# A change to a kernel

A Trainium2 kernel in raw Bass. Each change is traced through the code before it is run; then its result is given, and at the end why.

## The inputs

From the reference program:

~~~python
D_MODEL = 1024
BATCH = 1
SEQ = 512
DEPTH = 1
GLA_HEADS = 4
GLA_DK = D_MODEL // 2 // GLA_HEADS
GLA_DV = D_MODEL // GLA_HEADS
GLA_QK_W = GLA_HEADS * GLA_DK
GLA_V_W = GLA_HEADS * GLA_DV
GLA_GATE_RANK = 16
GLA_GATE_NORMALIZER = 16.0
GLA_LOG_GATE_MIN = -0.5
GLA_CHUNK = 64
SWA_HEADS = 8
SWA_KV_HEADS = 2
SWA_HEAD_DIM = 128
SWA_Q_W = SWA_HEADS * SWA_HEAD_DIM
SWA_KV_W = SWA_KV_HEADS * SWA_HEAD_DIM
SWA_WINDOW = 128
SWA_BLOCK = 128
ROPE_THETA = 10000.0
D_FF = -(-8 * D_MODEL // (3 * 256)) * 256
NORM_EPS = 1e-6
IN_SPLITS = (GLA_QK_W, GLA_QK_W, GLA_V_W, GLA_V_W, GLA_GATE_RANK, GLA_GATE_RANK,
             SWA_Q_W, SWA_KV_W, SWA_KV_W, D_MODEL, D_MODEL)
D_IN = sum(IN_SPLITS)
MEM_LEN = 256
DA_HEADS = 8
DA_HEAD_DIM = 64
DA_QK = DA_HEADS * 2 * DA_HEAD_DIM
DA_V = DA_HEADS * 2 * DA_HEAD_DIM
Q_BLOCK = 128
SSD_EXPAND = 2
SSD_INNER = SSD_EXPAND * D_MODEL
SSD_HEAD_DIM = 64
SSD_HEADS = SSD_INNER // SSD_HEAD_DIM
SSD_GROUPS = 4
SSD_STATE = 128
def setup_inputs(seed=0):
    out = dict(first_inputs(seed))
    for name, value in second_inputs(seed + 1).items():
        if name != "x":
            out[name + "_2"] = value
    return out
def setup_inputs(seed=0):
    import zlib
    import numpy as np
    out = dict(_drawn_inputs(seed))
    spreads = {}
    factors = {'gla_gate_bias_fwd': 8.0,
     'gla_gate_bias_bwd': 8.0,
     'gla_out_norm_g': 5.75,
     'swa_q_norm_g': 8.0,
     'swa_k_norm_g': 8.0,
     'swa_sinks': 8.0,
     'norm_ffn_g': 2.925,
     'ffn1_pre_g_2': 4.055,
     'ffn1_post_g_2': 5.74,
     'mix_pre_g_2': 2.84,
     'mix_post_g_2': 4.493,
     'b_gate_2': 8.0,
     'da_lambda_q1_2': 4.701,
     'da_lambda_k1_2': 8.0,
     'da_subln_g_2': 20.886,
     'ssd_conv_b_2': 4.117,
     'ssd_norm_g_2': 15.7,
     'xa_pre_g_2': 5.467,
     'xa_post_g_2': 25.931,
     'mem_norm_g_2': 3.531,
     'ffn2_pre_g_2': 40.06,
     'ffn2_post_g_2': 200.0,
     'ssd_D_2': 8.0}
    for name, (base, spread) in spreads.items():
        noise = np.random.default_rng([zlib.crc32(name.encode()), seed]).standard_normal(out[name].shape)
        drawn = base * np.exp(spread * noise) if base else spread * noise
        out[name] = __import__('jax').numpy.asarray(drawn.astype(out[name].dtype))
    for name, factor in factors.items():
        out[name] = (out[name] * factor).astype(out[name].dtype)
    return out
~~~

## The kernel

This version passes the check below. Parts that the changes do not touch are left out, as marked.

~~~python
from collections import namedtuple
from contextlib import ExitStack
import numpy as np
import concourse.bass as bass
from concourse import mybir
F32 = mybir.dt.float32
F32R = mybir.dt.float32r
ACT = mybir.ActivationFunctionType
ALU = mybir.AluOpType
AX = mybir.AxisListType.X
P = 128
S = 512
D = 1024
KC = D // P
EPS = 1e-6
SUBLN_EPS = 1e-5
EXP_LN_SET = "natural_log_exp_and_others"
# ... lines 18 to 24 left out
SSD_GROUPS, SSD_HEADS, SSD_P, SSD_STATE = 4, 32, 64, 128
XA_HEADS, XA_HD, MEM = 4, 256, 256
NT = S // P
# ... lines 28 to 31 left out
    cols, at = {}, 0
# ... lines 33 to 42 left out
        cols[name] = (at, n)
# ... lines 44 to 48 left out
def alloc(nc, ctx, c):
    def sb(name, shape, dt=F32):
        return ctx.enter_context(nc.sbuf_tensor(name, shape, dt))
# ... lines 52 to 55 left out
    c.raw = sb("w_raw", [P, 2, KC * P])
    c.w_hi = sb("w_hi", [P, 2, KC * P], F32R)
    c.w_lo = sb("w_lo", [P, 2, KC * P], F32R)
# ... lines 59 to 63 left out
    c.acc = [ctx.enter_context(nc.psum_tensor(f"acc{i}", [P, S], F32)) for i in range(2)]
    c.loaded = [[ctx.enter_context(nc.semaphore(f"w_loaded{i}_{h}")) for h in range(2)] for i in range(2)]
    c.hi_done = ctx.enter_context(nc.semaphore("w_hi_done"))
    c.lo_done = ctx.enter_context(nc.semaphore("w_lo_done"))
    c.used = ctx.enter_context(nc.semaphore("w_used"))
    c.acc_free = [ctx.enter_context(nc.semaphore(f"acc_free{i}")) for i in range(2)]
    c.stages = 0
    c.unit = 0
# ... lines 72 to 80 left out
def unit_halves(chunks):
    half = (chunks + 1) // 2
    return (0, slice(0, half * P)), (1, slice(half * P, chunks * P))
def load_unit(c, sp, slot, chunks, src, free=None, old=KC):
    for h, cols in unit_halves(chunks):
# ... lines 86 to 90 left out
def stream_loads(c, sp, stream, following, after=None):
# ... lines 92 to 106 left out
def split_hi(c, act, i, k, last=False):
# ... lines 108 to 112 left out
    for h, cols in unit_halves(chunks):
        act.wait_ge(c.loaded[k % 2][h], (c.unit // 2 + i * (n // 2) + k // 2 + 2) * 16)
        c.nc.scalar.activation(c.w_hi[:, k % 2, cols], c.raw[:, k % 2, cols], ACT.Copy).then_inc(c.hi_done, 1)
def split_lo(c, dve, i, k, last=False):
# ... lines 117 to 120 left out
    for h, cols in unit_halves(chunks):
# ... lines 122 to 124 left out
def wait_tile(c, eng, i, k):
    eng.wait_ge(c.used, c.unit + i * c.stream.n + k + 1)
def multiply_tile(c, pe, i, k0, t, parts, cols=slice(0, S), norm=None, between=None, keep=False):
# ... lines 128 to 152 left out
def wait_evacuated(c, eng, i, t):
    eng.wait_ge(c.acc_free[t % 2], c.tile // 2 + i * (c.stream.tiles // 2) + t // 2 + 2)
# ... lines 155 to 181 left out
    sem = lambda name: held.enter_context(c.nc.semaphore(tag + name))
# ... lines 183 to 185 left out
        phase = (stream, following, c.unit, c.tile)
        with ExitStack() as own:
            built = build(c, Scope(block, own), phase, *args)
        c.unit, c.tile = phase[2] + stream.rounds * stream.n, phase[3] + stream.rounds * stream.tiles
# ... lines 190 to 193 left out
    c.stream, c.following, c.unit, c.tile = phase
class MemoryNorm:
    def __init__(self, c, ctx, gain, source, hi, lo):
        sb, ps, sem = local(c, ctx)
# ... lines 198 to 200 left out
        self.loaded, self.squared, self.added, self.total, self.log_done, self.rstd_done, self.normed, self.hi_done, self.lo_done = (
            sem("mem_in"), sem("mem_squared"), sem("mem_added"), sem("mem_total"), sem("mem_log"), sem("mem_rstd"),
            sem("mem_normed"), sem("mem_hi"), sem("mem_lo"))
# ... lines 204 to 239 left out
        sem, sb = local(c, ctx)[2], local(c, room)[0]
# ... lines 241 to 243 left out
        self.hi_done, self.lo_done = sem("h_hi"), sem("h_lo")
# ... lines 245 to 283 left out
    def __init__(self, c, ctx, total, firsts, cols, slots, places=None, spots=None):
        sb, ps, sem = local(c, ctx)
        self.spots = spots
        self.c, self.total, self.firsts, self.slots, self.cols = c, total, firsts, slots, cols
# ... lines 288 to 311 left out
        sb, ps, sem = local(c, ctx)
        self.c, self.lam, self.bank = c, sb("lam", [P, LINE]), bank
        self.products, self.summed, self.exped, self.steps = sem("products"), sem("lam_sum"), sem("lam_exp"), sem("lam")
# ... lines 315 to 322 left out
    def exponentials(self, act):
        act.wait_ge(self.summed, 1)
        act.activation(self.lam[:, 4:6], self.bank[:, 0:2], ACT.Exp).then_inc(self.exped, 1)
# ... lines 326 to 333 left out
    phases, unit, tile = [], c.unit, c.tile
    for n, s in enumerate(order):
        phases.append((s, order[n + 1] if n + 1 < len(order) else following, unit, tile))
        unit, tile = unit + s.rounds * s.n, tile + s.rounds * s.tiles
    out_phase, up_phases, down_phase, last_phase = phases[0], phases[1::2], phases[2], phases[4]
    c.unit, c.tile = unit, tile
    sem, sb = local(c, ctx)[2], local(c, room)[0]
    root = LateRoot(c, ctx, room, banks[5])
    t = sb("gate_silu", [P, 2 * S])
    gate, silu = t[:, 0:S], t[:, S:2 * S]
# ... lines 344 to 346 left out
    gate_done, silu_done, up_done, hid_done, hid_hi_done, hid_lo_done = (
        sem("gate"), sem("silu"), sem("up"), sem("hid"), sem("hid_hi"), sem("hid_lo"))
# ... lines 349 to 353 left out
    mean_y, log_y, rooted_y, log_x, rooted_x, t_done, x_done, h_hi_done, h_lo_done, x_squared, x_added, x_squares_used = (
        sem("mean_y"), sem("log_y"), sem("root_y"), sem("log_x"), sem("root_x"), sem("t"), sem("x_halves"),
        sem("h_hi_halves"), sem("h_lo_halves"), sem("x_squared"), sem("x_added"), sem("x_squares_used"))
# ... lines 357 to 371 left out
        cols = HALVES[m]
# ... lines 373 to 415 left out
        for phase in phases:
# ... lines 417 to 444 left out
        for n, (_, cols) in enumerate(LAST):
# ... lines 446 to 493 left out
        for n, (row, cols) in enumerate(LAST):
# ... lines 495 to 556 left out
        for n, (row, cols) in enumerate(LAST):
# ... lines 558 to 584 left out
def front_programs(c, ctx, phase, inputs, gate_inputs, y_hi, y_lo):
    sb, ps, sem = local(c, ctx)
    x_in, small_in, ones_in, ident_in = inputs
    w_lr, up_in, keep_in, masks_in = gate_inputs
    H = GLA_HEADS
    v_tok, scores = sb("v_tok", [P, NT, 2 * P]), sb("scores", [P, NT, P])
    state, q_dec = sb("state", [P, 2, 3, 2 * P]), sb("q_dec", [P, 2, S])
    gate, sq, rstd, y = sb("gate", [P, 2, S]), sb("sq", [P, 2, S]), sb("rstd", [P, S]), sb("y", [P, 2, S])
# ... lines 593 to 601 left out
    X_PARTS = [(0, 1), (1, 2), (2, 4), (4, 6), (6, 8)]
# ... lines 603 to 610 left out
    low_done, lr_done, z_done, clamped, softplus, gated, cum_done = (
        sem("low"), sem("lr"), sem("z"), sem("clamped"), sem("softplus"), sem("gate_scaled"), sem("cum"))
    gate_raw, gate_done = sem("gate_raw"), sem("gate")
# ... lines 614 to 634 left out
    def sync(sp):
        enter(c, phase)
        def load_x(n):
            part = slice(*X_PARTS[n])
# ... lines 639 to 656 left out
    def tensor(pe):
        enter(c, phase)
        raw = [(y_hi, y_lo)]
        h = [(c.h_hi, c.h_lo)]
        def unit(i, u):
            multiply_tile(c, pe, 0, 6 * i + u, 6 * i + u, raw if i == 0 else h,
                          norm=Ready(h_lo_done, 0) if (i, u) == (1, 0) else None)
# ... lines 664 to 680 left out
        def mean_square():
# ... lines 682 to 726 left out
        def outputs(i):
            pe.wait_ge(masked, i + 1)
            pe.wait_ge(states, 6 * i + 6)
            for e in range(2):
                dv = slice(e * P, (e + 1) * P)
                for t in range(NT):
                    at = slice(t * P, (t + 1) * P)
                    inter = ([(0, t - 1)] if t > 0 else []) + ([(1, 2 - t)] if t < 3 else [])
                    pe.matmul(b[e][:, at], v_tok[:, t, dv], scores[:, t, :], start=True, stop=False)
                    for n, (d, s) in enumerate(inter):
                        mm = pe.matmul(b[e][:, at], state[:, d, s, dv], q_dec[:, d, at],
                                       start=False, stop=n == len(inter) - 1)
                mm.then_inc(out_done, 1)
# ... lines 740 to 750 left out
        multiply_tile(c, pe, 0, 1, 1, raw, between=lambda chunk: mean_square() if chunk == 2 else None)
# ... lines 752 to 789 left out
    def scalar(act):
# ... lines 791 to 809 left out
        def h_split(k):
            act.wait_ge(normed_done, k + 1)
            act.activation(c.h_hi[:, k, :], NORMED[k % 4], ACT.Copy).then_inc(h_hi_done, 1)
# ... lines 813 to 818 left out
        def exponentials(i):
            act.wait_ge(cum_done, 2 * (i + 1))
            if i > 0:
                act.wait_ge(states, 6 * i)
            for d in range(2):
                act.activation(decay[:, d, :], cum[:, i % 2, d, :], ACT.Exp).then_inc(exps, 1)
                act.activation(grow[:, d, :], cum[:, i % 2, d, :], ACT.Exp, scale=-1.0).then_inc(exps, 1)
        def value(i, e):
# ... lines 827 to 876 left out
        exponentials(0)
        h_split(3)
        h_split(4)
        split_hi(c, act, 0, 3)
# ... lines 881 to 894 stand in the diff
            wait_tile(c, act, 0, 6 * i)
            act.activation(q[:], c.acc[0][:], ACT.Copy, scale=float(GLA_DK) ** -0.5).then_inc(c.acc_free[0], 1)
            split_hi(c, act, 0, 6 * i)
            exponentials(i)
            wait_tile(c, act, 0, 6 * i + 1)
            act.activation(k_[:], c.acc[1][:], ACT.Copy).then_inc(c.acc_free[1], 1)
# ... lines 901 to 923 left out
    def vector(dve):
# ... lines 925 to 951 left out
        def h_split(k):
            dve.wait_ge(h_hi_done, k + 1)
            dve.tensor_tensor(c.h_lo[:, k, :], NORMED[k % 4], c.h_hi[:, k, :].bitcast(F32),
                              ALU.subtract).then_inc(h_lo_done, 1)
# ... lines 956 to 1103 left out
    last = (lambda pe: output_squares(pe, H - 1), lambda act: y_split_hi(act, H - 1), lambda dve: y_split_lo(dve, H - 1), y_lo_done)
    return Programs(sync, tensor, scalar, vector, None), last
class Attention:
    def __init__(self, c, ctx, keys, maps, dv, scale, bias, turns=2, places=None, banks=None):
        sb, ps, sem = local(c, ctx)
# ... lines 1109 to 1118 left out
            places = ([[sb(f"s{par}_{m}", [P, at * P]) for m in range(maps)] for par in range(2)], sb("pt", [P, at, P]))
        self.s, self.pt = places
        small = lambda name: sb(name, [P, 2, LINE // 2])[:, :, 0:self.n]
        self.ntop, self.den, self.rec = small("ntop"), small("den"), small("rec")
        self.turns = turns
# ... lines 1124 to 1128 left out
        self.turned, self.pt_done, self.outs, self.y_free = (
            sem("turned"), sem("pt"), sem("outs"), sem("y_free"))
# ... lines 1131 to 1161 left out
    def exponentials(self, act, g, par):
        for n in range(NT):
            count = self.keys[n][1] * P
            for m in range(self.maps):
                j = n * self.maps + m
                act.wait_ge(self.read, g * self.n + j + 3)
                s = self.s[par][m][:, self.at[n] * P:self.at[n] * P + count]
                act.activation(s, s, ACT.Exp, bias=self.ntop[:, par, j:j + 1], scale=-1.0,
                               accum_out=self.den[:, par, j:j + 1]).then_inc(self.exped, 1)
# ... lines 1171 to 1180 left out
    def take_transposes(self, act, g):
        act.wait_ge(self.outs, (g + 1) * self.dv)
        for n in range(NT):
            act.wait_ge(self.turned, 2 * NT + g * NT + n + 1)
            count = self.keys[n][1]
            act.activation(self.pt[:, self.at[n]:self.at[n] + count, :], self.turn[n % self.turns][:, 0:count * P],
                           ACT.Copy).then_inc(self.pt_done, 1)
    def outputs(self, pe, g, v_tok):
        pe.wait_ge(self.pt_done, self.turns + (g + 1) * NT)
        pe.wait_ge(self.y_free, (g + 1) * self.dv)
        for e in range(self.dv):
            for n in range(NT):
                first, count = self.keys[n]
                for a in range(count):
                    mm = pe.matmul(self.out[e][:, n * P:(n + 1) * P], v_tok(first + a, e), self.pt[:, self.at[n] + a, :],
                                   start=a == 0, stop=a == count - 1)
            mm.then_inc(self.outs, 1)
class GatedTiles:
    def __init__(self, c, ctx, y, out):
        sb, ps, sem = local(c, ctx)
# ... lines 1201 to 1220 left out
    def sigmoid(self, act, g):
        act.wait_ge(self.args, g + 1)
        act.activation(self.sig[:], self.sig[:], ACT.Exp).then_inc(self.done, 1)
# ... lines 1224 to 1231 left out
def swa_programs(c, ctx, phase, y_hi, y_lo, tables, y_gla, part, linear):
    sb, ps, sem = local(c, ctx)
    bias, cos, sin = sb("bias", [P, 3 * P]), sb("cos", [P, S]), sb("sin", [P, S])
    keys = swa_keys()
    att = Attention(c, ctx, keys, 1, 1, float(SWA_HD) ** -0.5,
                    lambda n: bias[:, (keys[n][0] - n + 1) * P:(keys[n][0] - n + 1 + keys[n][1]) * P])
    gated = GatedTiles(c, ctx, y_gla, part)
# ... lines 1239 to 1241 left out
    v, v_tok, sink_exp = sb("v", [P, S]), sb("v_tok", [P, NT, P]), sb("sink_exp", [P, 2, NT])
# ... lines 1243 to 1245 left out
        sem("tables"), sem("squared"), sem("total"), sem("log"), sem("rstd"), sem("normed"),
        sem("roped"), sem("mixed_free"))
    v_turned, v_done, sink_done, hi_done, chain, sinks_in = (
# ... lines 1249 to 1379 left out
    def vector(dve):
# ... lines 1381 to 1384 left out
        def body(i, last):
# ... lines 1386 to 1403 left out
            def weights(j):
                g, par = SWA_GRP * i + j, j % 2
                dve.wait_ge(att.exped, (g + 1) * NT)
                dve.wait_ge(sink_done, g + 1)
                chained(dve.tensor_tensor(att.den[:, par, :], att.den[:, par, :], sink_exp[:, par, :], ALU.add))
                chained(dve.reciprocal(att.rec[:, par, :], att.den[:, par, :]))
                for q in range(NT):
                    s = att.s[par][0][:, att.at[q] * P:(att.at[q] + keys[q][1]) * P]
                    dve.tensor_scalar(s, s, att.rec[:, par, q:q + 1], None, ALU.mult).then_inc(att.probs, 1)
# ... lines 1413 to 1447 left out
def mix_programs(c, ctx, phase, y, attended, before, out_hi, out_lo):
    sb, ps, sem = local(c, ctx)
    last_head, finish_hi, finish_lo, y_done = attended
    sig, total, term = sb("sig", [P, S]), sb("total", [P, 2, S]), sb("term", [P, S])
    sum_done, hi_done, lo_done = sem("sum"), sem("hi"), sem("lo")
# ... lines 1453 to 1499 left out
GH = SSD_HEADS // SSD_GROUPS
SUM, MINUS_SUM, DT, TO_END, WHOLE = range(5)
class SsdSteps:
    def __init__(self, c, ctx, tok, scratch, keep_in, last_in, banks, root):
        H = SSD_HEADS
        sb, ps, sem = local(c, ctx)
        self.c, self.tok, self.scratch, self.sources, self.root = c, tok, scratch, (keep_in[0:H, :], last_in), root
        self.keep, self.last = sb("keep", [H, S]), sb("last", [P, P])
# ... lines 1508 to 1510 left out
        self.tables_in, self.halved = sem("tables"), sem("projected_halves")
        self.act_done, self.dve_done, self.turn_done, self.tok_done, self.whole_done, self.stored = (
            sem("scalar_steps"), sem("vector_steps"), sem("turned"), sem("by_token"), sem("whole"), sem("stored"))
# ... lines 1514 to 1519 left out
    def store(self, sp):
        sp.wait_ge(self.dve_done, 9)
        sp.dma_start(self.scratch.rearrange("g j h s -> (g j h) s"), self.sums).then_inc(self.stored, 16)
# ... lines 1523 to 1529 left out
    def last_rows(self, pe):
        H = SSD_HEADS
        pe.wait_ge(self.tok_done, 1)
# ... lines 1533 to 1557 stand in the diff
        tok = self.tok
        act.wait_ge(self.dve_done, 10)
        act.activation(tok[:, :, TO_END], tok[:, :, TO_END], ACT.Exp).then_inc(self.tok_done, 1)
# ... lines 1561 to 1604 left out
def branch_programs(c, ctx, stream, following, places, y_hi, y_lo, causal, gain, part, steps, root_x, banks, lam, first_units, x_root):
    phase = (stream, following, c.unit, c.tile)
# ... lines 1607 to 1613 left out
    v_tok = sb("v_tok", [P, 2, NT, P])
# ... lines 1615 to 1618 left out
    gated, normed_done, h_hi_done, h_lo_done = sem("gated"), sem("normed"), sem("h_hi"), sem("h_lo")
    v_turned, squared, total, rstd_done, y_done, hi_done, lo_done, chain, scaled, v_done = (
# ... lines 1621 to 1640 left out
    def tensor(pe):
        enter(c, phase)
        h = [(c.h_hi, c.h_lo)]
        def unit(g, name):
            k = places[name, g]
            multiply_tile(c, pe, 0, k, k, h)
# ... lines 1647 to 1654 left out
        def outputs(g):
            pe.wait_ge(v_done, g + 1)
            att.outputs(pe, g, lambda kt, e: v_tok[:, g % 2, kt, :])
        def mean_square(g):
# ... lines 1659 to 1661 left out
        def value(j):
# ... lines 1663 to 1728 left out
    def scalar(act):
        enter(c, phase)
        def take_v_tok(g):
            act.wait_ge(v_turned, g + 1)
            act.activation(v_tok[:, g % 2], mixed[:], ACT.Copy).then_inc(mixed_free, 1)
            act.wait_ge(mixed_free, 2 * g + 1)
            act.sem_inc(v_done, 1)
        def square(g):
            act.wait_ge(att.outs, g + 2)
# ... lines 1738 to 1743 left out
        def y_split(g):
            act.wait_ge(y_done, g + 1)
# ... lines 1746 to 1759 stand in the diff
        att.start_act(act)
        for g in range(H):
            weights_hi(g, "q")
# ... lines 1763 to 1770 left out
            weights_hi(g, "k")
            if g > 0:
                square(g - 1)
            att.exponentials(act, g, g % 2)
            weights_hi(g, "v")
# ... lines 1776 to 1782 stand in the diff
                    weights_hi(n, "dt")
        att.take_transposes(act, H - 1)
# ... lines 1785 to 1796 stand in the diff
    def vector(dve):
        enter(c, phase)
        def take(g, name, to):
            k = places[name, g]
            wait_tile(c, dve, 0, k)
            dve.tensor_tensor(to, c.acc[k % 2][:], root_x[:], ALU.mult).then_inc(c.acc_free[k % 2], 1)
        def normalize(k):
            if k >= 4:
                dve.wait_ge(h_lo_done, k - 3)
            dve.scalar_tensor_tensor(normed[k % 4], c.x[:, k, :], vec(c, gain, k), root_x[:], ALU.mult, ALU.mult).then_inc(normed_done, 1)
        def low(k):
            dve.wait_ge(h_hi_done, k + 1)
            dve.tensor_tensor(c.h_lo[:, k, :], normed[k % 4], c.h_hi[:, k, :].bitcast(F32), ALU.subtract).then_inc(h_lo_done, 1)
# ... lines 1810 to 1812 left out
        def weights(g):
            par = g % 2
            dve.wait_ge(att.exped, (g + 1) * att.n)
            dve.reciprocal(att.rec[:, par, :], att.den[:, par, :]).then_inc(chain, 1)
            dve.wait_ge(chain, 2 * g + 1)
            second = att.rec[:, par, :].rearrange("p (n m) -> p n m", m=2)[:, :, 1]
            dve.tensor_scalar(minus[:], second, lam.lam[:, 7:8], None, ALU.mult).then_inc(chain, 1)
            dve.wait_ge(chain, 2 * g + 2)
            for n in range(NT):
                at = slice(att.at[n] * P, (att.at[n] + n + 1) * P)
                s2 = att.s[par][1][:, at]
                dve.tensor_scalar(s2, s2, minus[:, n:n + 1], None, ALU.mult).then_inc(scaled, 1)
            if g < H - 1:
                take_gate(g)
            for n in range(NT):
                at = slice(att.at[n] * P, (att.at[n] + n + 1) * P)
                s1, s2 = (att.s[par][m][:, at] for m in range(2))
                dve.wait_ge(scaled, NT * g + n + 1)
                dve.scalar_tensor_tensor(s1, s1, att.rec[:, par, 2 * n:2 * n + 1], s2,
                                         ALU.mult, ALU.add).then_inc(att.probs, 1)
# ... lines 1833 to 1840 left out
        def y_split(g):
# ... lines 1842 to 1851 left out
        for g in range(H):
# ... lines 1853 to 1875 left out
            if g == STEPS_BEHIND:
                for n in range(2):
                    k = places["dt", n]
                    wait_tile(c, dve, 0, k)
                    steps.take_half(dve, n, c.acc[k % 2]).then_inc(c.acc_free[k % 2], 1)
# ... lines 1881 to 1891 left out
                take_gate(g)
# ... lines 1893 to 1899 stand in the diff
            if 2 <= j < 6:
                normalize(2 * j - 4)
# ... lines 1902 to 1907 stand in the diff
    root_x = sb("root_x", [P, S])
# ... lines 1909 to 1960 left out
PLACES = {"y_ssd_lo": HID + 2560, "y_ssd_early": EARLY_AT, "heads_hi": HID, "heads_lo": HID + 16384, "keys": HID + 32768, "v_tok": HID + 40960,
# ... lines 1962 to 1968 stand in the diff
    xs, zs = sb("xs", [P, 2, S]), sb("z_silu", [P, 2, S])
# ... lines 1970 to 2014 left out
    def tensor(pe):
        enter(c, phase)
        def unit(name, i, between=None):
            k = places[name, i]
            multiply_tile(c, pe, 0, k, k, [(c.h_hi, c.h_lo)], between=between)
# ... lines 2020 to 2047 left out
        def outputs(p):
            pe.wait_ge(states, 5 * (p + 1))
            if p > 0:
                pe.wait_ge(moved_done, p)
                pe.wait_ge(skip_done, p)
            for t in range(1, NT):
                mm = pe.matmul(po[:, at(t)], state[:, t - 1, :], c_[:, at(t)], start=True, stop=True)
            mm.then_inc(off_done, 1)
            pe.wait_ge(weighed, p + 1)
            for h in range(2):
                for t in range(NT):
                    mm = pe.matmul(pd[64 * h:64 * h + 64, at(t)], xdt[:, t, SSD_P * h:SSD_P * (h + 1)],
                                   m[:, h, at(t)], start=True, stop=True)
            mm.then_inc(diag_done, 1)
        def mean_square(i):
# ... lines 2063 to 2066 left out
        def between(behind):
            def steps(chunk):
                for step, n in behind.get(chunk, ()):
                    step(n)
            return steps
        for i in range(G):
# ... lines 2073 to 2083 left out
            unit("z1", i, between({5: [(mean_square, i - 1), (outputs, p)] if i > 0 else [(outputs, p)]}))
            for j in range(2, GP):
                unit(f"x{j}", i, between({0: [(turn_x, p + j - 1)], 6: [(make_states, p + j - 1)]}))
                unit(f"z{j}", i, between({5: [(outputs, p + j - 1)]}))
        p = GP * G
# ... lines 2089 to 2095 stand in the diff
        enter(c, phase)
        def take(name, i):
# ... lines 2098 to 2101 left out
            act.activation(u[:, n % 2, 3:3 + S], c.acc[k % 2][:], ACT.Copy).then_inc(taken, 1)
            act.activation(conv[:, n % 2, :], c.acc[k % 2][:], ACT.Identity, scale=small("ssd_conv_w_2", 24 * i + 18 + n),
                           bias=small("ssd_conv_b_2", 6 * i + n)).then_inc(c.acc_free[k % 2], 1)
# ... lines 2105 to 2138 left out
        def square(p):
# ... lines 2140 to 2142 left out
            if j == 0:
                if i > 0:
                    act.wait_ge(total, i)
                act.activation(squares[:], y_out[:, p, :], ACT.Square).then_inc(summed, 1)
            else:
                act.activation(sq[:], y_out[:, p, :], ACT.Square).then_inc(squared, 1)
# ... lines 2149 to 2155 left out
        def gate(g):
            k = places["gate", g]
# ... lines 2158 to 2163 stand in the diff
            act.preload_act_table(ACT.Silu)
            silu("b", i)
# ... lines 2166 to 2168 left out
            act.activation(b_tok[:], pb[:], ACT.Copy).then_inc(b_tok_done, 1)
# ... lines 2170 to 2197 left out
    def vector(dve):
# ... lines 2199 to 2275 left out
        def normed_output(i):
            dve.wait_ge(rstd_done, i + 1)
            for p in range(GP * i, GP * (i + 1)):
# ... lines 2279 to 2284 stand in the diff
            p = GP * i
            convolve("b", i)
# ... lines 2287 to 2333 left out
def values_programs(c, ctx, phase, y, split, scanned, gates, part, memory):
# ... lines 2335 to 2340 left out
    hi_done, lo_done, sum_done = sem("y_hi"), sem("y_lo"), sem("sum")
# ... lines 2342 to 2417 left out
def tail_programs(c, held, streams, places, parts, at, mem_h, y, gains, out, valued):
# ... lines 2419 to 2427 left out
    with ExitStack() as own:
# ... lines 2429 to 2431 left out
        root_y, root_x, t = sb("root_y", [P, S]), sb("root_x", [P, S]), sb("t", [P, 2 * S])
        gate, silu, up, hid = sb("gate", [P, S]), sb("silu", [P, S]), sb("up", [P, S]), sb("hid", [P, S])
        zero, total_x = sb("zero", [P, MEM]), sb("ssq_x", [P, S])
        heads_hi, heads_lo, keys, v_tok, q, s0, s1, pt = at
        att = Attention(c, ctx, [(0, 2)] * NT, 1, 2, float(XA_HD) ** -0.5, lambda n: zero[:], turns=1, places=([[s0], [s1]], pt))
        v_bank = ps("v_bank")
        att.turn, att.turns = [att.turn[0], v_bank], 2
        full = slice(0, S)
        y_cols = [full] * 8 + [full] * 4 + [HALVES[0]] * 4 + [HALVES[1]] * 4 + [full] * 6 + [HALVES[0]] * 2 + [HALVES[1]] * 2
        y_sq = Squares(c, ctx, c.ssq, (0, 8, 20), y_cols, [2] * len(y_cols))
        x_sq = Squares(c, ctx, total_x, (0,), [full] * 8, [8] * 8,
                       spots=[s[:, k * S:(k + 1) * S] for s in (s0, s1) for k in range(2)] + [q[:, 0, e, :] for e in range(2)])
        x_squared, x_squares_used = sem("x_squared"), sem("x_squares_used")
        zeroed, merged_hi, merged_lo = sem("zeroed"), sem("merged_hi"), [sem("merged_lo_even"), sem("merged_lo_odd")]
        v_raw, v_done, hi_done, chain = sem("v_raw"), sem("v_tok"), sem("y_hi"), sem("vector_chain")
        mean_y, log_y, rooted_y, mean_x, log_x, rooted_x = (
            sem("mean_y"), sem("log_y"), sem("root_y"), sem("mean_x"), sem("log_x"), sem("root_x"))
# ... lines 2449 to 2455 stand in the diff
        assert all(places["v", r, 0] % 2 == 0 for r in range(2))
# ... lines 2457 to 2466 left out
        def part(dve, n, j):
# ... lines 2468 to 2518 left out
        def mean_of_x(pe):
# ... lines 2520 to 2539 left out
        def tensor(pe):
# ... lines 2541 to 2544 left out
            def unit(u, sources, behind={}, **kw):
                def between(chunk):
                    for step, *n in behind.get(chunk, ()):
                        step(*n)
                k = places[u]
                multiply_tile(c, pe, 0, k, k, sources, between=between, **kw)
            def memory(n, g, e, behind={}):
                unit((n, g, e), mem, behind, cols=slice(0, MEM))
            def values(r, n):
# ... lines 2554 to 2558 left out
                for a in range(4):
                    j, kt = (a % 2, a // 2) if by_tile else divmod(a, 2)
# ... lines 2561 to 2567 left out
                    if chunk == KC - 1:
                        mm.then_inc(c.used if kt == 1 else v_raw, 1)
                if not by_tile:
# ... lines 2571 to 2577 stand in the diff
            def turns(g, *blocks):
                pe.wait_ge(v_done, XA_HEADS)
# ... lines 2580 to 2586 stand in the diff
            memory("k", 0, 0)
            memory("k", 0, 1)
# ... lines 2589 to 2595 left out
                if m == 0:
                    mean_of_y(pe, 0, KC)
# ... lines 2598 to 2604 stand in the diff
                        behind[1] = [(outputs, g - 2)]
                    unit(("q", g, 0), h, behind)
                    unit(("q", g, 1), h, {5: [(turns, g - 1, 0, 1)], 7: [(turns, g - 1, 2, 3)]})
            last = XA_HEADS - 1
            def xo_chunks(n, chunks):
# ... lines 2610 to 2613 left out
                for j in chunks:
                    pe.wait_ge(att.y_free, 2 + j + 1)
# ... lines 2616 to 2664 left out
            for m in range(2):
                for n in range(2):
                    k = 6 + 2 * m + n
                    multiply_tile(c, pe, 0, k * per, k, sources, HALVES[m],
                                  between=lambda chunk: mean_of_y(pe, 3, 28) if (m, n, chunk) == (1, 0, 7) else None)
            mean_of_y(pe, 4, 30)
        def scalar(act):
# ... lines 2672 to 2682 left out
            def take_values(r, kt):
                act.activation(v_tok[:, 2 * r:2 * r + 2, kt, :], c.acc[kt][:].rearrange("p (g f) -> p g f", g=2),
                               ACT.Copy).then_inc(c.acc_free[kt], 2)
                wait_evacuated(c, act, 0, places["v", r, 2 + kt])
                act.sem_inc(v_done, 1)
            def take_heads(g):
                for e in range(2):
                    act.wait_ge(att.outs, 2 + 2 * g + e + 1)
                    act.activation(heads_hi[:, 2 * g + e, :], att.out[e][:], ACT.Copy).then_inc(hi_done, 1)
            def split_merged(n):
                act.wait_ge(merged_done, n + 1)
                act.activation(heads_hi[:, n, :], y[:, n, :], ACT.Copy).then_inc(merged_hi, 1)
            def weights(u):
                split_hi(c, act, 0, places[u])
            def steps(n, first, end):
                for j in range(first, end):
# ... lines 2699 to 2711 stand in the diff
            att.start_act(act)
            for n in range(KC):
                k = places["mo", n]
                weights(("mo", n))
# ... lines 2716 to 2724 left out
                    if FIRST_NORM.index(("add", j)) // 2 + 2 == m:
                        steps(0, j, j + 1)
# ... lines 2727 to 2741 stand in the diff
            take_heads(last - 1)
            att.take_transposes(act, last)
# ... lines 2744 to 2748 left out
            def take_y(k, row, cols):
                wait_tile(c, act, 0, k)
                act.activation(y[:, row, cols], c.acc[k % 2][:, cols], ACT.Copy).then_inc(c.acc_free[k % 2], 1)
# ... lines 2752 to 2793 left out
        def vector(dve):
            def merged_low(n):
                dve.wait_ge(merged_hi, n + 1)
                dve.tensor_tensor(heads_lo[:, n, :], y[:, n, :], heads_hi[:, n, :].bitcast(F32),
                                  ALU.subtract).then_inc(merged_lo[n % 2], 1)
            def weights(u):
                split_lo(c, dve, 0, places[u])
# ... lines 2801 to 2808 stand in the diff
                dve.reciprocal(att.rec[:, g % 2, :], att.den[:, g % 2, :]).then_inc(chain, 1)
# ... lines 2810 to 2813 left out
            def heads_low(g):
                for e in range(2):
                    dve.wait_ge(hi_done, 2 * g + e + 1)
                    dve.tensor_tensor(heads_lo[:, 2 * g + e, :], att.out[e][:], heads_hi[:, 2 * g + e, :].bitcast(F32),
                                      ALU.subtract).then_inc(att.y_free, 1)
            def take_y(k, row, cols):
                wait_tile(c, dve, 0, k)
                dve.tensor_copy(y[:, row, cols], c.acc[k % 2][:, cols]).then_inc(c.acc_free[k % 2], 1)
# ... lines 2822 to 2835 left out
                    take_lo(dve, 0, j)
            enter(c, cross)
# ... lines 2838 to 2847 stand in the diff
                take_y(places["mo", n], n, full)
                if n == KC - 1:
                    y_sq.gather(dve, n)
                weights(("mo", n))
            order = MEMORY_UNITS
            for m, u in enumerate(order):
                weights(u)
                for step, j in FIRST_NORM[2 * m - 2:2 * m] if m > 0 else ():
                    beside(step, j)
            for step, j in FIRST_NORM[2 * len(order) - 2:]:
# ... lines 2858 to 2864 stand in the diff
                    att.maxima(dve, g - 1, (g - 1) % 2)
                take_q(g, 0)
                weights(("q", g, 0))
# ... lines 2868 to 2924 left out
            for n in range(10):
# ... lines 2926 to 2931 left out
                dve.tensor_copy(y[:, row, cols], c.acc[n % 2][:, cols]).then_inc(c.acc_free[n % 2], 1)
# ... lines 2933 to 2935 left out
                if n == 8:
# ... lines 2937 to 2946 stand in the diff
                y_sq.gather(pool, n)
# ... lines 2948 to 2986 left out
def build_program(nc, a, out):
# ... lines 2988 to 3008 left out
    units, scan_places = scan_units(a)
    s_ssd = Stream(1, units, len(units))
    s_sout = Stream(1, [(KC, lambda i, g=g, u=u: a["w_ssd_out"][g, u]) for g in range(KC) for u in (1, 2)], KC)
# ... lines 3012 to 3016 left out
    def pair(ctx, name, chunks, cols=S):
        return (ctx.enter_context(nc.sbuf_tensor(name + "_hi", [P, chunks, cols], F32R)),
                ctx.enter_context(nc.sbuf_tensor(name + "_lo", [P, chunks, cols], F32R)))
    def buf(ctx, name, shape):
        return ctx.enter_context(nc.sbuf_tensor(name, shape, F32))
    def placed(name, shape, dt):
        return nc.alloc_sbuf_tensor_at(name, shape, dt, offset=PLACES[name])
    scratch = nc.dram_tensor("ssd_sums", (SSD_GROUPS, GH // 2, 2, S), F32).ap()
    c.fwd_mask = a["masks"][:, 0]
    with ExitStack() as ctx:
        alloc(nc, ctx, c)
        with ExitStack() as mix:
# ... lines 3029 to 3034 left out
            y_swa, part = pair(mix, "y_swa", KC), buf(mix, "part_gla", [P, KC, S])
# ... lines 3036 to 3039 left out
        part = buf(part_place, "part_attn", [P, KC, S])
        with ExitStack() as mix:
            tok = buf(mix, "tok", [P, SSD_GROUPS, 5, NT, GH])
            with ExitStack() as g:
                first.close()
                middle_block(c, g, front, swa, mix_, merged, merged_done, (s_out, (s_gu1, s_gu2), (s_dn1, s_dn2)), s_da, s_ssd,
                             ("norm_ffn_g", "ffn1_pre_g_2", "ffn1_post_g_2", "mix_pre_g_2"), DOWN, part, branch_places,
                             a["causal"], (tok, scratch, a["keep"], a["last"]))
            block.close()
            last = ctx.enter_context(ExitStack())
# ... lines 3050 to 3056 stand in the diff
            at = [placed(n, shape, dt) for n, shape, dt in (
                ("heads_hi", [P, KC, S], F32R), ("heads_lo", [P, KC, S], F32R), ("keys", [P, XA_HEADS, 2, MEM], F32),
                ("v_tok", [P, XA_HEADS, 2, 2 * P], F32), ("q", [P, 2, 2, S], F32),
                ("s0", [P, NT * 2 * P], F32), ("s1", [P, NT * 2 * P], F32), ("pt", [P, NT * 2, P], F32))]
# ... lines 3061 to 3157 left out
~~~

## The check

Each version is built for the chip and then run in the instruction-level simulator with its race detector on. The run must end, and the outputs must be finite and agree with the reference within bounds. A version can fail by a data race, a semaphore race, a deadlock, NaN or inf, wrong values, a read of memory that it has not written, or a refusal by the build. The simulator fills memory that was never written with NaN and refuses most reads of bytes that still belong to an earlier tile.

## Change 1, to the kernel above

~~~diff
--- before.py
+++ after.py
@@ -881,14 +881,13 @@
         h_split(5)
         h_split(6)
         split_hi(c, act, 0, 4)
-        act.wait_ge(gate_raw, 1)
-        act.activation(gate[:, 0, :], gate[:, 0, :], ACT.Silu).then_inc(gate_done, 1)
-        h_split(7)
         key_tokens(0)
         value_tokens(0)
+        h_split(7)
         split_hi(c, act, 0, 5)
-        act.wait_ge(gate_raw, 2)
-        act.activation(gate[:, 1, :], gate[:, 1, :], ACT.Silu).then_inc(gate_done, 1)
+        for e in range(2):
+            act.wait_ge(gate_raw, e + 1)
+            act.activation(gate[:, e, :], gate[:, e, :], ACT.Silu).then_inc(gate_done, 1)
         act.preload_act_table_set(EXP_LN_SET)
         soft_gate(1)
         for i in range(1, H):
@@ -1533,25 +1532,24 @@
         pe.wait_ge(self.tables_in, 32)
         pe.matmul(self.whole[:, 0:NT * H], self.last[:], self.by_tok[:], start=True, stop=True).then_inc(self.whole_done, 1)
     def exponentials(self, act):
-        act.preload_act_table_set(EXP_LN_SET)
         act.activation(self.a_neg[:], vec(self.c, "ssd_A_log_2", parts=SSD_HEADS), ACT.Exp).then_inc(self.act_done, 1)
         act.wait_ge(self.dve_done, 1)
         act.activation(self.e, self.x, ACT.Abs).then_inc(self.act_done, 1)
         act.wait_ge(self.act_done, 2)
         act.activation(self.e, self.e, ACT.Exp, scale=-1.0).then_inc(self.act_done, 1)
     def logarithm(self, act):
-        act.preload_act_table_set(EXP_LN_SET)
         act.wait_ge(self.dve_done, 2)
         act.activation(self.v, self.u, ACT.Ln).then_inc(self.act_done, 1)
     def tables(self, act):
         tok, H = self.tok, SSD_HEADS
-        act.preload_act_table_set(EXP_LN_SET)
         act.wait_ge(self.turn_done, 2)
         act.activation(self.by_tok[:], self.turned[0][:, 0:NT * H], ACT.Copy).then_inc(self.tok_done, 1)
         act.wait_ge(self.tok_done, 1)
         act.activation(tok[:, :, SUM], self.grouped(self.by_tok[:]), ACT.Copy).then_inc(self.tok_done, 1)
         act.activation(tok[:, :, MINUS_SUM], self.grouped(self.by_tok[:]), ACT.Copy, scale=-1.0).then_inc(self.tok_done, 1)
         act.activation(tok[:, :, DT], self.grouped(self.turned[1][:, 0:NT * H]), ACT.Copy).then_inc(self.tok_done, 1)
+    def whole_table(self, act):
+        tok, H = self.tok, SSD_HEADS
         act.wait_ge(self.whole_done, 1)
         act.activation(tok[:, :, WHOLE], self.grouped(self.whole[:, 0:NT * H]), ACT.Exp).then_inc(self.tok_done, 1)
     def end_table(self, act):
@@ -1746,14 +1744,12 @@
             act.activation(y_hi[:, g, :], y[:], ACT.Copy).then_inc(hi_done, 1)
         def weights_hi(g, name):
             split_hi(c, act, 0, places[name, g])
-        def gate(g):
+        def sigmoid(g):
             k = places["gate", g]
-            weights_hi(g, "gate")
             act.preload_act_table(ACT.Sigmoid)
             bias = c.small[:, SMALL["b_gate_2"][0] + g:SMALL["b_gate_2"][0] + g + 1]
             wait_evacuated(c, act, 0, k)
             act.activation(part[:, g, :], part[:, g, :], ACT.Sigmoid, bias=bias).then_inc(gated, 1)
-            act.preload_act_table_set(EXP_LN_SET)
         def high(k):
             act.wait_ge(normed_done, k + 1)
             act.activation(c.h_hi[:, k, :], normed[k % 4], ACT.Copy).then_inc(h_hi_done, 1)
@@ -1776,7 +1772,10 @@
             if g > 0:
                 roots(g - 1)
                 y_split(g - 1)
-            gate(g)
+            weights_hi(g, "gate")
+            if g < H - 1:
+                sigmoid(g)
+                act.preload_act_table_set(EXP_LN_SET)
             take_v_tok(g)
             if g == STEPS_BEHIND:
                 for n in range(2):
@@ -1785,12 +1784,15 @@
         square(H - 1)
         roots(H - 1)
         y_split(H - 1)
+        steps.tables(act)
         for j in range(KC):
-            weights_hi(j, "value")
+            if j < KC - 1:
+                weights_hi(j, "value")
             if j == 0:
-                steps.tables(act)
+                steps.whole_table(act)
             if j == 2:
                 steps.end_table(act)
+                sigmoid(H - 1)
             if 2 <= j < 6:
                 high(2 * j - 4)
                 high(2 * j - 3)
@@ -1893,7 +1895,7 @@
         normed_output(H - 1)
         y_split(H - 1)
         dve.wait_ge(att.turned, (2 + H - 1) * NT)
-        for j in range(KC):
+        for j in range(KC - 1):
             product(j)
             if j == 1:
                 steps.to_end(dve)
@@ -1902,6 +1904,7 @@
                 normalize(2 * j - 3)
                 low(2 * j - 4)
                 low(2 * j - 3)
+        dve.wait_ge(gated, KC)
     return Programs(sync, tensor, scalar, vector, gpsimd)
 def middle_block(c, ctx, front, swa, mix, merged, merged_done, streams, s_branch, following, gains, parts, part, places, causal, steps):
     sb, ps, sem = local(c, ctx)
@@ -1962,7 +1965,7 @@
           "q": HID + 53248, "s0": HID + 61440, "s1": HID + 65536, "mem_h_hi": HID + 69632, "mem_h_lo": HID + 77824,
           "pt": HID + 86016}
 @programs
-def scan_programs(c, ctx, phase, places, tok, scratch, y_out, gates, y_split):
+def scan_programs(c, ctx, phase, places, tok, scratch, part, y_out, gates, y_split):
     sb, ps, sem = local(c, ctx)
     GP, G = GH // 2, SSD_GROUPS
     u, conv = sb("conv_in", [P, 2, LINE + S]), sb("conv", [P, 2, S])
@@ -2089,7 +2092,7 @@
         unit("gate", 0, between({0: [(turn_x, p - 1)], 6: [(make_states, p - 1)]}))
         unit("gate", 1, between({5: [(outputs, p - 1)]}))
         unit("gate", 2)
-        unit("gate", 3, between({2: [(mean_square, G - 1)]}))
+        unit("gate", 3, between({5: [(mean_square, G - 1)]}))
         for g in range(4, KC):
             unit("gate", g)
     def scalar(act):
@@ -2158,6 +2161,10 @@
             split_hi(c, act, 0, k)
             bias = c.small[:, SMALL["b_gate_2"][0] + KC + g:SMALL["b_gate_2"][0] + KC + g + 1]
             act.activation(gates[:, g, :], c.acc[k % 2][:], ACT.Sigmoid, bias=bias).then_inc(c.acc_free[k % 2], 1)
+        act.wait_ge(c.used, c.unit)
+        for h, cols in unit_halves(KC):
+            act.wait_ge(c.loaded[1][h], (c.unit // 2 + 1) * 16)
+            act.activation(c.w_hi[:, 1, cols], c.raw[:, 1, cols], ACT.Copy).then_inc(c.hi_done, 1)
         act.wait_ge(padded, 1)
         for i in range(G):
             take("b", i)
@@ -2279,6 +2286,12 @@
                 dve.scalar_tensor_tensor(y_out[:, p, :], y_out[:, p, :], small("ssd_norm_g_2", p), rstd[:],
                                          ALU.mult, ALU.mult).then_inc(y_out_done, 1)
         dve.memset(u[:, :, 0:3], 0.0).then_inc(padded, 1)
+        dve.wait_ge(c.used, c.unit)
+        dve.tensor_tensor(part[:, KC - 1, :], part[:, KC - 1, :], c.acc[1][:], ALU.mult).then_inc(c.acc_free[1], 1)
+        for h, cols in unit_halves(KC):
+            dve.wait_ge(c.hi_done, 2 * (c.unit + 1) + 1 + h)
+            dve.tensor_tensor(c.w_lo[:, 1, cols], c.raw[:, 1, cols], c.w_hi[:, 1, cols].bitcast(F32),
+                              ALU.subtract).then_inc(c.lo_done, 1)
         dve.wait_ge(padded, 1)
         dve.wait_ge(mask_in, 16)
         for i in range(G):
@@ -2449,7 +2462,7 @@
         t_done, x_done, h_hi_done, h_lo_done = sem("t"), [sem("x_even"), sem("x_odd")], sem("h_hi"), sem("h_lo")
         gate_done, silu_done, up_done, hid_done, hid_hi_done, hid_lo_done = (
             sem("gate"), sem("silu"), sem("up"), sem("hid"), sem("hid_hi"), sem("hid_lo"))
-        stored = sem("stored")
+        stored, q_rooted = sem("stored"), sem("q_rooted")
         sources = [(hid_hi[:, a:b, :], hid_lo[:, a:b, :]) for a, b in parts]
         heads = (heads_hi, heads_lo)
         XO0, XO_A, XO_B = places["xo", 0], places["xo", 4, 0], places["xo", 4, 1]
@@ -2571,7 +2584,9 @@
                     mm.then_inc(c.used, 1)
             def scores(g, *blocks):
                 for n in blocks:
-                    if n == 0:
+                    if n == 0 and g == 0:
+                        pe.wait_ge(q_rooted, 2)
+                    elif n == 0:
                         for e in range(2):
                             wait_evacuated(c, pe, 0, places["q", g, e])
                     att.score_tile(pe, g, n, lambda m: [(q[:, g % 2, e, :], keys[:, g, e, :]) for e in range(2)])
@@ -2580,7 +2595,12 @@
                 for n in blocks:
                     att.transpose_tile(pe, g, g % 2, n)
             def outputs(g):
-                att.outputs(pe, g, lambda kt, e: v_tok[:, g, kt, e * P:(e + 1) * P])
+                pe.wait_ge(att.pt_done, att.turns + (g + 1) * NT)
+                pe.wait_ge(att.y_free, (g + 1) * 2)
+                for e in range(2):
+                    for a in range(2):
+                        mm = pe.matmul(att.out[e][:], v_tok[:, g, a, e * P:(e + 1) * P], pt[:, a::2, :], start=a == 0, stop=a == 1)
+                    mm.then_inc(att.outs, 1)
             enter(c, cross)
             att.start_pe(pe)
             pe.wait_ge(mem_done, 2)
@@ -2598,7 +2618,7 @@
             for g in range(XA_HEADS):
                 if g == 0:
                     unit(("q", 0, 0), h, norm=Ready(h_lo_done, 0))
-                    unit(("q", 0, 1), h, {1: [(mean_of_x, pe)]})
+                    unit(("q", 0, 1), h, {5: [(mean_of_x, pe)]})
                 else:
                     behind = {3: [(scores, g - 1, 0, 1)], 7: [(scores, g - 1, 2, 3)]}
                     if g > 1:
@@ -2699,13 +2719,12 @@
                     take_hi(act, n, j)
                     square_x(act, n, j)
             enter(c, cross)
-            act.preload_act_table_set(EXP_LN_SET)
             act.wait_ge(c.used, c.unit)
-            for n in range(4):
+            for n in range(3):
                 split_merged(n)
             take(("k", 0, 0))
             weights(("k", 0, 0))
-            for n in range(4, KC):
+            for n in range(3, KC):
                 split_merged(n)
             take(("k", 0, 1))
             weights(("k", 0, 1))
@@ -2727,15 +2746,18 @@
             for j in range(KC):
                 if FIRST_NORM.index(("add", j)) // 2 + 2 >= len(order):
                     steps(0, j, j + 1)
+            for e in range(2):
+                k = places["q", 0, e]
+                wait_tile(c, act, 0, k)
+                act.activation(q[:, 0, e, :], c.acc[k % 2][:], ACT.Copy).then_inc(c.acc_free[k % 2], 1)
+                weights(("q", 0, e))
             root_of_x(act, 0)
-            for g in range(XA_HEADS):
+            for g in range(1, XA_HEADS):
                 if g > 1:
                     take_heads(g - 2)
-                if g > 0:
-                    att.exponentials(act, g - 1, (g - 1) % 2)
+                att.exponentials(act, g - 1, (g - 1) % 2)
                 weights(("q", g, 0))
-                if g > 0:
-                    att.take_transposes(act, g - 1)
+                att.take_transposes(act, g - 1)
                 weights(("q", g, 1))
             last = XA_HEADS - 1
             att.exponentials(act, last, last % 2)
@@ -2801,8 +2823,6 @@
             def take_q(g, e):
                 k = places["q", g, e]
                 wait_tile(c, dve, 0, k)
-                if g == 0 and e == 0:
-                    dve.wait_ge(rooted_x, 1)
                 dve.tensor_tensor(q[:, g % 2, e, :], c.acc[k % 2][:], root_x[:], ALU.mult).then_inc(c.acc_free[k % 2], 1)
             def probabilities(g):
                 dve.wait_ge(att.exped, (g + 1) * NT)
@@ -2838,10 +2858,10 @@
             att.start_dve(dve)
             dve.memset(zero[:], 0.0).then_inc(zeroed, 1)
             dve.wait_ge(zeroed, 1)
-            for n in (0, 2):
+            for n in range(3):
                 merged_low(n)
             weights(("k", 0, 0))
-            for n in (4, 6):
+            for n in range(3, KC):
                 merged_low(n)
             weights(("k", 0, 1))
             for n in range(KC):
@@ -2858,7 +2878,13 @@
                 beside(step, j)
             for j in range(1, KC):
                 x_sq.gather(dve, j)
-            for g in range(XA_HEADS):
+            for e in range(2):
+                weights(("q", 0, e))
+            dve.wait_ge(rooted_x, 1)
+            for e in range(2):
+                wait_evacuated(c, dve, 0, places["q", 0, e])
+                dve.tensor_tensor(q[:, 0, e, :], q[:, 0, e, :], root_x[:], ALU.mult).then_inc(q_rooted, 1)
+            for g in range(1, XA_HEADS):
                 if g > 1:
                     heads_low(g - 2)
                 if g > 0:
@@ -2937,10 +2963,6 @@
                     steps(3, 6, KC + 2)
             steps(4, 0, KC + 2)
         def gpsimd(pool):
-            for n in range(1, KC, 2):
-                pool.wait_ge(merged_hi, n + 1)
-                pool.tensor_tensor(heads_lo[:, n, :], y[:, n, :], heads_hi[:, n, :].bitcast(F32),
-                                   ALU.subtract).then_inc(merged_lo[n % 2], 1)
             for n in range(KC - 1):
                 y_sq.gather(pool, n)
             for n in range(8, 15):
@@ -3050,7 +3072,7 @@
             with ExitStack() as ssd:
                 y_ssd, gates = buf(ssd, "y_ssd", [P, 2 * KC, S]), buf(ssd, "gates", [P, KC, S])
                 y_split = (placed("y_ssd_lo", [P, 2 * KC, S], F32R), placed("y_ssd_early", [P, EARLY, S], F32R))
-                scan, scanned = scan_programs(c, last, s_ssd, s_sout, scan_places, tok, scratch, y_ssd, gates, y_split)
+                scan, scanned = scan_programs(c, last, s_ssd, s_sout, scan_places, tok, scratch, part, y_ssd, gates, y_split)
                 mem_h = [placed(n, [P, KC, MEM], F32R) for n in ("mem_h_hi", "mem_h_lo")]
                 values, valued = values_programs(c, last, s_sout, s_cross, y_ssd, y_split, scanned, gates, part, ("mem_norm_g_2", a["mem"], *mem_h))
         with part_place:
~~~

### Trace

1. Inventory, in diff order.
- Front scalar: both `gate` Silu calls move after `key_tokens(0)`, `value_tokens(0)`, `h_split(7)`, `split_hi(…,5)`.
- SsdSteps: three table preloads go; `tables` splits, leaving the WHOLE column to `whole_table`.
- Branch scalar: `gate` becomes `sigmoid`; the one for H-1 runs at value j == 2; `steps.tables` precedes the value loop; `weights_hi(7,"value")` goes.
- Branch vector: `product(7)` goes; `dve.wait_ge(gated, KC)` is added.
- Scan: takes `part`; act and DVE do the removed hi/lo split of slot 1 and the product from `acc[1]`; `mean_square` moves to chunk 5 of gate 3.
- Cross PE: `q_rooted` guards scores(0); `outputs` uses `pt[:, a::2, :]` into a whole bank; `mean_of_x` moves from chunk 1 to chunk 5 of ("q",0,1).
- Cross scalar: 3/5 split of `split_merged`; new unscaled copies `acc` -> `q[:,0,e,:]` before `root_of_x`.
- Cross DVE: all `merged_low`; in-place `q[:,0,e]*root_x`. Pool: its odd `merged_low` goes.

2. Front. Do the moved Silu calls lose a wait? `gate_raw` 1 and 2 are still awaited in order, and `gate_done` still rises by one for each. `key_tokens(0)` now comes ahead of `h_split(7)`. A cycle would need PE's token transposes to wait for h, or `gate_done` to gate them; those PE lines are left out. The printed `unit` asks for `h_lo_done` only at (1,0), the second head, which gives no cycle from the printed lines.

3. Preloads. Removing `preload_act_table_set` leaves the ACTIVATEs themselves. The Trainium skill (ScalarE: Activation LUTs) says the back end places a load before an activation that needs one, so this could cost time at most, and not values. It also warns that a function missing from the active set gives wrong values silently; nothing printed disables that placement.

4. `tables` before the value loop. It awaits `turn_done` 2. Formerly `whole_done` was awaited at j == 0, before `weights_hi(1,"value")`, so PE reached `last_rows` with the weights for value units 0 and 1 only. Those were split by calls before the loop. The new order omits `weights_hi(0,"value")` before the wait, which serves unit value 2. DVE's product(0) presumably pairs with that split, and `to_end` is at j == 1, after it. PE's exact turn position is left out; no printed dependency closes a cycle.

5. Sigmoid of head 7. It awaits `acc_free` from `take_gate(7)`, which DVE does before the products. Products 0 to 6 use parts 0 to 6, gated earlier. `dve.wait_ge(gated, KC)` orders part[:,7] before the scan's product. The body of `product` is left out.

6. The scan split. `split_hi(k)` waits `(c.unit//2 + k//2 + 2)*16` and writes slot k%2, so it prepares unit k+2. For k = n-1 with n even, this is (U+n)/2 + 1 in the new phase's units: `(c.unit // 2 + 1) * 16`. Slot 1 agrees. `wait_tile` for k = n-1 gives used >= U+n, which is the new `c.used, c.unit`. `hi_done` counts two halves per unit: unit c.unit+1 gives 2*(c.unit+1)+1+h. The last value tile is odd, `acc[1]`, and its `acc_free[1]` increment stands. PE's scan unit 0 uses slot 0 and acc[0], both already served by product(6), so nothing blocks. The SBUF and PSUM operands are legal for DVE: one PSUM input, fp32.

7. Cross, merged halves. DVE now produces n = 0..7 in order, incrementing `merged_lo[n % 2]` four times each. For n = 0,1,2, `merged_hi` reaches 3 before act's `take(("k",0,0))`; then DVE's weights follow act's. The later five come after act's weights on both engines. No cycle. `heads_lo` has one writer now.

8. `outputs`. `pt[:, a::2, :]` selects blocks a, a+2, a+4, a+6: shape [128,4,128], 512 columns. Tile n's key block a is pt[2n+a] because each n holds two blocks. Output columns n*128 match. One start and one stop per bank is a clean accumulation group of 512 fp32, exactly one bank.

9. The new q copies. `act.activation(q[:, 0, e, :], c.acc[k % 2][:], ACT.Copy)` follows only `wait_tile(c, act, 0, k)`. Who else touches those bytes? `x_sq = Squares(..., spots=[s[:, ...] ...] + [q[:, 0, e, :] for e in range(2)])` with `[8] * 8` slots: four pieces of s0 and s1 and both halves of `q[:,0]` hold squares of x rows. Six spots, and probably two ordinary slots, make the eight; rows 1 to 7 therefore fill at least one row into q[:,0,0], whichever end the list starts from. The Squares body is left out, but the slots are named as storage and the count needs them.

10. Who reads them? DVE: `for j in range(1, KC): x_sq.gather(dve, j)`, printed right before the new `for e in range(2): weights(("q", 0, e))`. Formerly `take_q(0,0)` was on DVE, after these gathers, and waited for `rooted_x`, which depends on the full mean; the write came last. The diff removes `dve.wait_ge(rooted_x, 1)` from the writer and moves the writer to act.

11. Does `used` for ("q",0,0) imply the gathers are over? PE runs `unit(("q", 0, 0), h, norm=Ready(h_lo_done, 0))`. Its requirements are h_lo, produced by `take_lo` inside the FIRST_NORM steps, all issued on DVE ahead of the gathers; its weights, whose low half DVE split at the memory units, also ahead; and `acc_free` from earlier tiles. `mean_of_x(pe)`, the PE step that needs the total, is in ("q",0,1), chunk 5, later than tile ("q",0,0). So no path runs from gather(6) or gather(7) to act's copy of e = 0.

12. Could act itself hold the order? Its last entries before are `steps(0, j, j+1)`, ending in squares; the gathers consume them. With eight slots, no square of rows 0 to 7 awaits a freed slot, and act's program has no printed wait on a gather. The e = 1 copy is different: wait_tile(q,0,1) includes `mean_of_x` at chunk 5, which needs the gathered sum. That closes e = 1 and leaves e = 0 open. DVE has up to seven 512-column fp32 adds queued while PE runs one unit. A write before the gather would also put q values in the mean.

13. Rest of this chain. `q_rooted` reaches 2 after DVE's in-place products; DVE waits for act's `acc_free` through `wait_evacuated`, and for `rooted_x`. Act gets to `root_of_x` after `weights(("q",0,1))`; DVE's weights come before its wait. PE's scores(0) at chunk 3 of ("q",1,0) waits for both. No cycle.

14. Weighing. Hand-over counts in the scan agree, and outputs and merged halves agree. The fault met is act's write of `q[:,0,0,:]` against DVE's read of the square stored there, with nothing between them. The remaining uncertainty is the unseen slot mapping in Squares. Forecast: a data race in the tail phase.

Verdict before the run: it fails with a data race (chance of passing: 17 in 100).

### Result

The version failed with a data race.

~~~text
RaceCondition: Single-core race (core 0)
READ(q_11381) without proper synchronization with prior op WRITE(q_11381) which is Activation instruction #1673, but this READ is only synchronized with Activation instructions through #1671.
Prior Instruction I-17696 : ACT Activation wait:S[w_used]>=355 out=[dt.float32@q_11381_set:[[2048, 128], [1, 512]]] in=[dt.float32@acc0_set:[[512, 128], [1, 512]], 0, 1, 0] func=ActivationFunctionType.Copy  update:S[acc_free0]++1
Current Instruction I-19493 : DVE TensorTensor wait:S[22_summed]>=6 out=[dt.float32@19_ssq_x_set:[[512, 128], [1, 512]]] in=[dt.float32@19_ssq_x_set:[[512, 128], [1, 512]], dt.float32@q_11381_set:[[2048, 128], [1, 512]]] op=AluOpType.add  update:S[22_summed]++1
~~~

## Trying a fix

Step 11 found this, and step 14 names it: Activation #1673, waiting `w_used` >= 355 and reading `acc0`, is the copy for e = 0; the unordered DVE add into `19_ssq_x`, waiting `22_summed` >= 6, is the gather. The e = 1 tile's wait can guard both copies.

~~~diff
--- before.py
+++ after.py
@@ -2747,4 +2747,5 @@
                 if FIRST_NORM.index(("add", j)) // 2 + 2 >= len(order):
                     steps(0, j, j + 1)
+            wait_tile(c, act, 0, places["q", 0, 1])
             for e in range(2):
                 k = places["q", 0, e]
~~~

Tile ("q", 0, 1) finishes after `mean_of_x` at chunk 5, which likely waits for the last gather, so both copies follow every read of the squares. That tile uses the other accumulator and weights likely split during the memory units, so it should need nothing behind the new wait. The risks are a left-out wait that closes a cycle, and a later fault in the new `q_rooted` path or the strided `outputs`. Chance of passing: 87 in 100.

The patched version passed the check.

The pass bears out that holding the e = 0 copy for tile ("q", 0, 1) puts it behind the gathers; the patched version was not run on a chip. The patch cures the fault, though it orders more than the last gather: the e = 0 copy and `weights(("q", 0, 0))` no longer overlap that tile. That `mean_of_x` waits for the gathers, and which units split the weights of tile ("q", 0, 1), were guesses at left-out lines. No run tested one hunk alone.

## Why change 1 failed

The rule comes from the message: a read must be synchronized with a write to the same bytes on another engine. For e = 0 the wait on `c.used` shows that PE finished tile ("q", 0, 0), not that DVE's adds have read the squares kept in `spots`.

Before the change `take_q(0, e)` ran on DVE after the gathers and behind `dve.wait_ge(rooted_x, 1)`.

A chip would be harmed: the Trainium skill (Trainium Architecture — The Big Picture) says engines run in parallel and unsynchronized access to the same memory is a real hazard. A late add would put q values into the sum of squares. Not run.

The trace in hindsight. Steps 9 to 12 decided it.

Step 4 is false in "with the weights for value units 0 and 1 only". The old loop called `weights_hi(0, "value")` before `steps.tables`, so by step 6's mapping units 0, 1 and 2 were served. In the new code `whole_table` still follows that call; of the waits on other engines only the one on `turn_done` comes earlier.

Step 1 is false in "both `gate` Silu calls move after": only the first call moves past those calls, since the second already stood after `split_hi(c, act, 0, 5)`. This does not touch the fault.

Step 6 is false in "both already served by product(6)": the high half of slot 0 is split on act by `weights_hi(6, "value")`. The change keeps that call, so this does not touch the fault either.

Step 9 guessed the slot mapping, and step 12 had no body of `square_x`; the message settles that q is read by an add into the sum of squares. Step 12 also took the wait inside `mean_of_x` from left-out lines, and the pass of the patched version fits it. Steps 2, 4, 5 and 6 lean on left-out PE or `product` lines. The patched version keeps those hunks, so the check finds no fault there.

To carry over. When a write moves to another engine, list every use of those bytes, temporary ones such as entries of `spots` included, and check that the new write is ordered, directly or through other waits, after every earlier read on another engine.
